# A change to a kernel

A Trainium2 kernel in Tile. Each change is traced through the code before it is run; then its result is given, and at the end why.

## The inputs

From the reference program:

~~~python
D_MODEL = 1024
BATCH = 1
SEQ = 256
DEPTH = 1
CTX_LEN = 256
GRID_W = 64
N_HEADS = 8
HEAD_DIM = 64
D_ATTN = N_HEADS * 2 * HEAD_DIM
D_HYENA = D_MODEL
SHORT_CONV = 3
FILTER_EMB = 33
FILTER_ORDER = 64
DECAY_TARGET = 1e-2
FAST_DECAY_PCT = 0.3
SLOW_DECAY_PCT = 1.5
D_FF = 2816
ROPE_THETA = 10000.0
Q_BLOCK = 128
N_MOD = 9
N_PROJ = 3 * D_HYENA + 3 * D_ATTN + 2 * D_MODEL
SPLITS = (3 * D_HYENA, 3 * D_HYENA + D_ATTN, 3 * D_HYENA + 2 * D_ATTN, 3 * D_HYENA + 3 * D_ATTN)
EPS = 1e-6
RWKV_HEAD = 64
RWKV_HEADS = 8
RWKV_DIM = RWKV_HEADS * RWKV_HEAD
W_LORA = 64
A_LORA = 64
G_LORA = 128
DECAY_SCALE = math.exp(-0.5)
LNX_EPS = 64e-5
ATT_HEADS = 8
ATT_KV_HEADS = 2
ATT_HEAD = 64
ATT_DIM = ATT_HEADS * ATT_HEAD
KV_DIM = ATT_KV_HEADS * ATT_HEAD
WINDOW = 128
BLOCK = 128
NEG_INF = -1e30
N_EXPERTS = 16
CAPACITY_FACTOR = 2
EXPERT_FF = 1024
NORM_EPS = 1e-6
RWKV_COLS = 3 * RWKV_DIM + G_LORA + 2 * W_LORA + 2 * A_LORA
_drawn_inputs = setup_inputs
def setup_inputs(seed=0):
    out = dict(first_inputs(seed))
    for name, value in second_inputs(seed + 1).items():
        if name != "x":
            out[name + "_2"] = value
    return out
def setup_inputs(seed=0):
    import zlib
    import numpy as np
    out = dict(_drawn_inputs(seed))
    spreads = {}
    factors = {'norm_g': 3.218,
     'hy_conv_b': 47.46,
     'filt_b1': 5.152,
     'filt_b2': 4.894,
     'filt_b3': 3.166,
     'filt_freq': 8.0,
     'lambda_q1': 5.025,
     'lambda_k1': 7.134,
     'subln_g': 92.349,
     'w_up_f_2': 3.54,
     'w_up_b_2': 3.886,
     'k_k_2': 200.0,
     'ln_x_b_2': 7.825,
     'attn_sink_2': 14.864,
     'a_up_f_2': 2.703,
     'a_up_b_2': 2.935,
     'k_a_2': 3.783,
     'ln_x_w_2': 2.955}
    for name, (base, spread) in spreads.items():
        noise = np.random.default_rng([zlib.crc32(name.encode()), seed]).standard_normal(out[name].shape)
        drawn = base * np.exp(spread * noise) if base else spread * noise
        out[name] = jnp.asarray(drawn.astype(out[name].dtype))
    for name, factor in factors.items():
        out[name] = (out[name] * factor).astype(out[name].dtype)
    return out
~~~

## The kernel

This version passes the check below. Parts that the changes do not touch are left out, as marked.

~~~python
import itertools
import math
from contextlib import ExitStack
import numpy as np
import concourse.bass as bass
import concourse.tile as tile
from concourse import mybir
F32 = mybir.dt.float32
F32R = mybir.dt.float32r
BF16 = mybir.dt.bfloat16
U32 = mybir.dt.uint32
I32 = mybir.dt.int32
# ... lines 13 to 17 left out
D = 1024
KT = 8
FF = 2816
FF_PARTS = (4, 4, 4, 4, 2, 4)
EPS = 1e-6
TWO_PI_HI = 6.28125
TWO_PI_LO = 2.0 * math.pi - 6.28125
ROUND = 12582912.0
DECAY = math.exp(-0.5)
# ... lines 27 to 35 stand in the diff
    ("c", 8), ("c_ctx", 8), ("b_ada", 72), ("norm_g", 48), ("hy_conv_w", 72), ("hy_conv_b", 24),
    ("hy_bias", 8), ("subln_g", 1), ("norm_mix_g_2", 8), ("mu_prev_2", 15), ("mu_next_2", 15),
    ("a0_f_2", 4), ("a0_b_2", 4), ("k_k_2", 4), ("k_a_2", 4), ("r_k_2", 4), ("ln_x_w_2", 4), ("ln_x_b_2", 4),
    ("norm_ffn_g_2", 8),
]
_PVO = {}
_n = 0
for _name, _w in _PV:
# ... lines 44 to 46 left out
class Net:
    def __init__(self, tc, A, out, tap=None):
# ... lines 49 to 52 left out
        self.psum_pool("ps1", mm=3, at=3, aux=2)
# ... lines 54 to 60 left out
        self.junk = self.cst.tile([128, 1], F32, name="junk")
        self.eps = self.cst.tile([128, 1], F32, name="eps")
        nc.vector.memset(self.eps, EPS)
    def pool(self, name, bufs, space=None, side=None, es=None):
# ... lines 65 to 75 left out
        self.ps = self.pool(name, 1, space=PSUM, es=self.psx)
    def pt(self, tag, shape):
        return self.ps.tile(shape, F32, name=tag, tag=tag, bufs=self.banks[tag])
# ... lines 79 to 81 left out
    def mm(self, shape):
        return self.pt("mm", shape)
    def at(self, shape):
        return self.pt("at", shape)
    def aux(self, shape):
        return self.pt("aux" if "aux" in self.banks else "a0", shape)
# ... lines 88 to 93 left out
    def weights(self, src, ring=False):
        nc = self.nc
        kt, cols = src.shape[1:]
        raw = self.raw_tile() if ring else self.wp.tile([128, kt, cols], F32, name="raw", tag="raw", bufs=self.n_raw)
        nc.sync.dma_start(out=raw, in_=src)
# ... lines 99 to 101 left out
        for k in range(0, kt, n):
            self.split(raw[:, k:k + n], hi[:, k:k + n], lo[:, k:k + n])
# ... lines 104 to 107 left out
    def mm3(self, ps, w, x, first, last):
# ... lines 109 to 111 left out
        nc.tensor.matmul(out=ps, lhsT=w[1], rhs=x[0], start=False, stop=last)
    def gemm(self, *args, **kw):
        for _ in self.gemm_steps(*args, **kw):
            pass
    def gemm_steps(self, src, x, n, consume, c0=0, c1=None, steps=1, ring=False):
        i = 0
        for c in range(c0, src.shape[0] if c1 is None else c1):
            hi, lo = self.weights(src[c], ring)
            kt, w = src.shape[2:]
            for m in range(w // 128):
                ps = self.mm([128, n])
                s = slice(m * 128, m * 128 + 128)
                for k in range(kt):
                    self.mm3(ps, (hi[:, k, s], lo[:, k, s]), (x[0][:, k, :], x[1][:, k, :]), k == 0, k == kt - 1)
                    if k < kt - 1 and (k + 1) % (kt // steps) == 0:
# ... lines 127 to 130 left out
    @staticmethod
    def run(steps):
        for _ in steps:
            pass
    @staticmethod
    def weave(main, side, per=1):
        for _ in main:
            for _ in range(per):
# ... lines 139 to 145 stand in the diff
    def rstd(self, parts):
        nc = self.nc
        r = self.wk.tile([128, 1], F32, name="rstd", tag="rstd", bufs=6)
        if parts.shape[-1] > 1:
            nc.vector.tensor_reduce(out=r, in_=parts, axis=AX.X, op=ALU.add)
            parts = r
        nc.scalar.activation(out=r, in_=parts, func=AF.Sqrt, scale=1.0 / D, bias=self.eps)
        nc.vector.reciprocal(out=r, in_=r)
        return r
    def stats(self, n=1):
        return [self.wk.tile([128, 4], F32, name="stat", tag="stat", bufs=8) for _ in range(n)]
    def diagonal(self, col, pool=None):
        d = (pool or self.wk).tile([128, 128], F32, name="diag", tag="diag", bufs=4 if pool else DIAG)
        self.nc.vector.tensor_scalar(out=d, in0=self.ident, scalar1=col, scalar2=None, op0=ALU.mult)
        return d
    def row(self, a, pool, tag):
        nc = self.nc
        out = []
        for n in range(2):
            out.append(pool.tile([128, 512], F32, name="row", tag=tag, bufs=2))
            ps = self.aux([128, 512])
# ... lines 167 to 172 left out
        for tt, d in enumerate(diag):
            self.nc.tensor.matmul(out=ps[:, tt * 128:tt * 128 + 128], lhsT=s[tt][:, k * 128:k * 128 + 128], rhs=d, start=True, stop=True)
    def ada_start(self):
        nc = self.nc
        self.sc = self.wk.tile([128, 8, 2], F32, name="sc")
        for v, nm in enumerate(("c", "c_ctx")):
            nc.scalar.activation(out=self.sc[:, :, v], in_=self.p(nm, 0, 8), func=AF.Silu)
        self.mods = self.wk.tile([128, 72, 2], F32, name="mods")
        self.nlam = self.wk.tile([128, 1], F32, name="nlam")
    def ada_raw(self, chunk, q, half, pool, bufs):
        raw = pool.tile([128, 4, 256], F32, name="araw", tag="araw", bufs=bufs)
        self.nc.sync.dma_start(out=raw, in_=self.A["w_ada"][chunk * 4 + q, :, half * 4:half * 4 + 4, :])
        return raw
    def ada_pe(self, chunk, q, pool):
        nc = self.nc
        ps = self.at([2, 256])
        for half in range(2):
            raw = self.ada_raw(chunk, q, half, pool, 10)
            for k in range(4):
                nc.tensor.matmul(out=ps, lhsT=self.sc[:, half * 4 + k, :], rhs=raw[:, k, :], start=(half + k == 0),
                                 stop=(half * 4 + k == 7))
        row = pool.tile([2, 256], F32, name="arow", tag="arow", bufs=2)
        nc.vector.tensor_copy(out=row, in_=ps)
        pc = self.mm([128, 2, 2])
        for m in range(2):
            nc.tensor.matmul(out=pc[:, m, :], lhsT=row[:, m * 128:m * 128 + 128], rhs=self.ident[0:2, 0:2], start=True, stop=True)
# ... lines 199 to 205 stand in the diff
            for v, acc in enumerate(accs):
                ps = self.aux([128, 2])
                for m in range(2):
                    nc.tensor.matmul(out=ps[:, m:m + 1], lhsT=acc[:, m * 128:m * 128 + 128], rhs=self.ones[:, 0:1],
                                     start=True, stop=True)
                o = chunk * 8 + q * 2
                nc.vector.tensor_tensor(out=self.mods[:, o:o + 2, v], in0=ps, in1=self.p("b_ada", o, 2), op=ALU.add)
# ... lines 213 to 219 stand in the diff
                        if half + k == 0:
                            nc.vector.tensor_scalar(out=acc, in0=raw[:, k, :], scalar1=c, scalar2=None, op0=ALU.mult)
                        else:
                            nc.vector.scalar_tensor_tensor(out=acc, in0=raw[:, k, :], scalar=c, in1=acc, op0=ALU.mult, op1=ALU.add)
                if half and late:
                    finish(*late.pop())
                yield
            late.append((chunk, q, accs))
        finish(*late.pop())
        yield
    def pre_coef(self, v, g, scale):
        a = self.wk.tile([128, 8], F32, name="coef", tag="coef", bufs=2)
        self.nc.vector.scalar_tensor_tensor(out=a, in0=self.mods[:, scale * 8:scale * 8 + 8, v], scalar=1.0,
                                            in1=self.p("norm_g", g * 8, 8), op0=ALU.add, op1=ALU.mult)
        return a
    def post_row(self, pool, tag, v, g, gate, factor):
        a = self.wk.tile([128, 8], F32, name="coef", tag="coef", bufs=2)
# ... lines 237 to 249 stand in the diff
    def prenorm(self, s, v, g, shift, scale, squares, h):
        nc = self.nc
        a = self.pre_coef(v, g, scale)
        diag = [self.diagonal(self.rstd(squares[tt][:, 0:2])) for tt in range(2)]
        yield
        for k in range(KT):
            ps = self.at([128, T])
            self.turned(ps, s, k, diag)
            t = self.wk.tile([128, T], F32, name="nt", tag="nt", bufs=3)
# ... lines 259 to 265 left out
    def ffn_hidden(self, l, h, y, n, pl, side=iter(())):
# ... lines 267 to 269 left out
        for part, nt in enumerate(FF_PARTS):
            hid = [pl.tile([128, nt, n], F32R, name=f"hid{i}", tag=f"hid{i}") for i in "hl"]
            for j in range(0, nt, 2):
# ... lines 273 to 275 left out
                for i, w in enumerate((wg, wu)):
                    for m in range(2):
                        ps = self.pt(("mm", "at")[i], [128, n])
# ... lines 279 to 284 left out
                        else:
                            nc.vector.tensor_tensor(out=a[m], in0=a[m], in1=ps, op=ALU.mult)
                            self.split(a[m], hid[0][:, j + m, :], hid[1][:, j + m, :])
                        next(side, None)
            done += nt
            if part == len(FF_PARTS) - 1:
                return hid
            for c in range(2):
                w = self.weights(self.A[f"w_ff_out{l}{part}"][c])
                for tt in range(n // 128):
                    ps = self.out_tile(hid, w, tt)
                    o = y[:, tt, c * 512:c * 512 + 512]
                    if part == 0:
                        nc.scalar.copy(out=o, in_=ps)
                    else:
                        nc.vector.tensor_tensor(out=o, in0=o, in1=ps, op=ALU.add)
                    next(side, None)
    def out_tile(self, hid, w, tt):
        ps = self.mm([128, 512])
        n = hid[0].shape[1]
        t = slice(tt * 128, tt * 128 + 128)
# ... lines 306 to 320 stand in the diff
        self.wk_es = ExitStack()
        self.wk = self.pool("wk", 1, side="left", es=self.wk_es)
        self.sx = self.cst.tile([128, 2, D], F32, name="sx")
        self.xs = [self.sx[:, tt, :] for tt in range(2)]
        self.weight_pool(3, 2)
        self.filt_es = ExitStack()
        pf = self.pool("filt", 1, side="left", es=self.filt_es)
        self.h_es = ExitStack()
        hp = self.pool("h", 1, side="right", es=self.h_es)
        pair = lambda: [hp.tile([128, KT, 2 * T], F32R, name=f"h{q}", tag=f"h{q}") for q in "hl"]
        self.pair = pair
        cut = [slice(0, T), slice(T, 2 * T)]
        part = lambda x, i: [q[:, :, cut[i]] for q in x]
        self.u = pf.tile([128, KT, T], F32, name="u")
        self.x1 = [pf.tile([128, T], F32, name=f"x1{m}") for m in range(2)]
        es = ExitStack()
        pl = self.pool("ffn0", 1, es=es, side="right")
        yt = pl.tile([128, 4, D], F32, name="y")
        y = yt.rearrange("p a d -> p (a d)").rearrange("p (k t) -> p k t", k=KT)
# ... lines 340 to 345 stand in the diff
            for i, q in enumerate((1, 0)):
                self.ada_pe(q, 0, tmp)
                nc.sync.dma_start(out=(self.sx, ctx)[i], in_=self.A["xc"][i])
            for i in range(2):
                sums = self.stats(2)
                for tt in range(2):
                    for n in range(2):
                        self.square_sum(x[2 * i + tt][:, n * 512:n * 512 + 512], sums[tt][:, n:n + 1], n + tt == 0)
                diag += [self.diagonal(self.rstd(st[:, 0:2]), tmp) for st in sums]
            h = pair()
            for q in range(4):
                for k in (2 * q, 2 * q + 1):
                    ps = self.mm([128, 2 * T])
                    self.turned(ps, x, k, diag)
                    if k % 2:
# ... lines 361 to 369 stand in the diff
                                               op0=ALU.add, op1=ALU.mult)
                for j in range(2):
                    k = 2 * q + j
                    for i in range(2):
                        t = self.wk.tile([128, T], F32, name="nt", tag="nt", bufs=3)
                        nc.scalar.activation(out=t, in_=y[:, k, cut[i]], func=AF.Identity, scale=a[:, j, i:i + 1],
                                             bias=self.mods[:, k, i:i + 1])
                        self.split(t, h[0][:, k, cut[i]], h[1][:, k, cut[i]])
        pl = self.pool("ffn0h", 1, es=es, side="right")
        items = [(ch, q, 2 if ch < 5 else 1) for ch in range(2, 9) for q in range(4)]
        h3 = pf.tile([64, T], F32, name="h3")
        side = itertools.chain(self.ada_steps(items, pl), self.filter_mlp(pl, h3), self.filters(pl, pf, h3))
        hid = self.ffn_hidden(0, h, yt, 2 * T, pl, side)
        for _ in side:
            pass
        ctx = []
        for tt in range(2):
            ctx.append(pl.tile([128, D], F32, name="ctx", tag="araw", bufs=2))
            nc.sync.dma_start(out=ctx[tt], in_=self.A["xc"][1, :, tt])
# ... lines 389 to 402 stand in the diff
        for _ in side:
            pass
        es.close()
    def filters(self, pl, pf, h3):
        dft = [self.dft_table(pl, i) for i in range(2)]
        self.tcol = pl.tile([128, 2], F32, name="tcol")
        self.nc.scalar.dma_start(out=self.tcol, in_=self.A["tcol"])
        self.hy = [([pf.tile([128, 2, 512], F32, name=f"K{i}{n}") for i in "rs"], pf.tile([128, 4], F32, name=f"rn{n}"))
                   for n in range(2)]
        yield
        for n in range(4):
            yield from self.hyena_filter(pl, h3, n, dft)
    def dft_table(self, pl, i, eng=None):
        raw = pl.tile([128, 2, T], F32, name="dftr", tag="dec", bufs=1)
        self.nc.scalar.dma_start(out=raw, in_=self.A["dft"][:, i])
        t = [pl.tile([128, 2, T], F32R, name=f"dft{i}{q}") for q in "hl"]
        self.split(raw, t[0], t[1], eng)
        return t
    def filter_mlp(self, pl, h3):
        nc = self.nc
        tmp = lambda nm: pl.tile([128, 256], F32, name=nm, tag=nm, bufs=1)
        f = pl.tile([128, 2, 256], F32, name="w4", tag="w4").rearrange("p a b -> p (a b)")[0:64, 0:208]
        nc.scalar.dma_start(out=f, in_=self.A["fpk"])
        z = tmp("habs0")[0:33]
        nc.scalar.dma_start(out=z, in_=self.A["zT"])
        a, n = tmp("habs1")[0:64], tmp("delta")[0:64]
        h = z
        for i in range(3):
            ps = self.aux([64, T])
# ... lines 432 to 440 left out
            h = tmp("dec")[0:64] if i < 2 else h3
            nc.scalar.activation(out=h, in_=a, func=AF.Sin)
            yield
        pr = tmp("delta")[0:64, 0:2]
# ... lines 445 to 447 left out
        ps = self.aux([128, 2])
        nc.tensor.matmul(out=ps, lhsT=self.ones[0:64, :], rhs=pr, start=True, stop=True)
        e = tmp("habs1")[:, 0:2]
# ... lines 451 to 454 left out
    def hyena_filter(self, pl, h3, n, dft):
# ... lines 456 to 458 left out
        part = lambda nm: [pl.tile([128, 2, 256], F32R, name=f"{nm}{i}", tag=f"{nm}{i}") for i in "hl"]
        tmp = lambda nm: pl.tile([128, 256], F32, name=nm, tag=nm, bufs=1)
        hp, hm = part("ya"), part("yb")
        dl = tmp("delta")
# ... lines 463 to 465 left out
        ab = []
        for mt in range(2):
            dec = tmp("dec")
            nc.scalar.activation(out=dec, in_=dl, func=AF.Exp, scale=self.tcol[:, mt:mt + 1])
            ps = self.aux([128, 2, 256])
# ... lines 471 to 475 left out
            a, b = tmp(f"habs{mt}"), tmp("hsum")
# ... lines 477 to 479 left out
            ab.append(a)
            for dst, op in ((hp, ALU.add), (hm, ALU.subtract)):
                b = tmp("hsum")
# ... lines 483 to 487 left out
        psn = self.aux([128, 2])
        for j in range(2):
            for mt in range(2):
                nc.tensor.matmul(out=psn[:, j:j + 1], lhsT=ab[mt][:, j * 128:j * 128 + 128], rhs=self.ones[:, 0:1],
# ... lines 492 to 494 left out
        for ft in range(2):
            ps = self.aux([128, 2, 256])
# ... lines 497 to 505 left out
    def hyena_conv(self, pl, n, dft, u, ypre):
# ... lines 507 to 509 left out
        part = lambda nm: [pl.tile([128, 2, 512], F32R, name=f"{nm}{i}", tag=f"{nm}{i}") for i in "hl"]
        ut = part("ut")
        for tt in range(2):
# ... lines 513 to 561 left out
    def mixer_z(self, g):
# ... lines 563 to 569 left out
        yield from self.gemm_steps(self.A["w_in"], hx, T, keep, 4 + g, 5 + g)
        yield from self.gemm_steps(self.A["w_in"], hx, T, mul, 8 + g, 9 + g)
    def mixer(self):
# ... lines 573 to 576 left out
        with ExitStack() as es:
            pl = self.pool("mix", 1, es=es, side="right")
            yh = [pl.tile([128, KT, T], F32R, name=f"yh{i}", tag=f"yh{i}") for i in "hl"]
            with ExitStack() as es2:
# ... lines 581 to 587 left out
                for g in range(2, 4):
                    self.weave(self.mixer_z(g), convs[0], 2)
                side = itertools.chain(*convs)
                self.weave(self.gemm_steps(w, hx, T, lambda m, ps: self.short_conv(ps, m, x0[:, m, :]), 0, 4), side, 2)
                for _ in side:
# ... lines 593 to 600 left out
            o = [p2.tile([128, KT, T], F32R, name=f"o{i}") for i in "hl"]
# ... lines 602 to 606 left out
            values = lambda: [pa.tile([128, 4, 256], F32R, name=f"v{q}", tag=f"v{q}", bufs=2) for q in "hl"]
            def kvq(g, kk, qq, v):
                hi, lo = self.weights(w[16 + g])
                for m in range(2):
# ... lines 611 to 616 left out
                    t = [pa.tile([128, 2 * T], F32R, name=f"k{q}", tag=f"k{q}", bufs=3) for q in "hl"]
# ... lines 618 to 621 left out
                def q_done(m, ps):
                    t = [pa.tile([128, T], F32R, name=f"q{q}", tag=f"q{q}", bufs=3) for q in "hl"]
                    self.rope(pa, ps, rope[:, 0:2, :], t[0], t[1])
                    qq.append(t)
                yield from self.gemm_steps(w, hx, T, q_done, 12 + g, 13 + g)
# ... lines 627 to 636 left out
            for g in range(4):
                kk, qq, v = [], [], []
                self.weave(kvq(g, kk, qq, v), side)
                for _ in side:
# ... lines 641 to 643 left out
            for _ in range(2):
                for q in "hl":
# ... lines 646 to 649 left out
            self.weave(self.gemm_steps(w, hx, T, gates_done, 24, 32), side, 1)
            for _ in side:
# ... lines 652 to 656 left out
            def da_done(m, ps):
                t = self.wk.tile([128, T], F32, name="da", tag="nt", bufs=3)
# ... lines 659 to 664 left out
            row = self.post_row(pl, "row", 0, 3, 5, 1.0)
            sums = self.stats(2)
            for c in range(4):
                hi, lo = self.weights(self.A["w_o"][c])
                o = slice(c * 256, c * 256 + 256)
                for tt in range(2):
                    ps = self.mm([128, 256])
                    t = slice(tt * 128, tt * 128 + 128)
                    for k in range(KT):
                        self.mm3(ps, (mix[0][:, k, t], mix[1][:, k, t]), (hi[:, k, :], lo[:, k, :]), k == 0, k == KT - 1)
# ... lines 675 to 680 stand in the diff
        self.weight_pool(4, 3)
        with ExitStack() as es:
            pl = self.pool("ffn1", 1, es=es, side="right")
            h = [pl.tile([128, KT, T], F32R, name=f"h{q}") for q in "hl"]
            self.run(self.prenorm(self.xs, 0, 4, 6, 7, self.squares, h))
            y = pl.tile([128, 2, D], F32, name="y")
# ... lines 687 to 695 stand in the diff
        psq = self.aux([128, 2, T])
        for m in range(2):
            q, k = qq[m], kk[m]
            pT = [pa.tile([128, 4, T], F32R, name=f"pT{i}", tag=f"pT{i}", bufs=2) for i in "hl"]
            for qt in range(2):
                st = pa.tile([128, 4], F32, name="st", tag="st", bufs=4)
                p = []
                for mp in range(2):
# ... lines 704 to 725 left out
            sq = self.wk.tile([128, T], F32, name="sq", tag="nt", bufs=3)
            nc.scalar.activation(out=sq, in_=raw_o[:, m, :], func=AF.Square)
            nc.tensor.matmul(out=psq[:, m, :], lhsT=self.ones, rhs=sq, start=True, stop=True)
# ... lines 729 to 734 left out
    def plain_norm(self, s, squares, g, h):
        nc = self.nc
        diag = [self.diagonal(self.rstd(squares[tt][:, 0:2])) for tt in range(2)]
        for k in range(KT):
            ps = self.pt(("a0", "a1")[k % 2], [128, T])
# ... lines 740 to 743 left out
    def block2(self):
        nc = self.nc
        A = self.A
        self.psum_pool("ps2", mm=2, a0=2, a1=2, a2=1, a3=1)
# ... lines 748 to 750 left out
        h = [ph.tile([128, KT, T], F32R, name=f"h2{q}") for q in "hl"]
        gates = ph.tile([128, 16, T], F32, name="gates")
        self.weight_pool(2, 2)
        with ExitStack() as es2:
# ... lines 755 to 759 left out
            with ExitStack() as es3:
# ... lines 761 to 765 left out
                self.plain_norm(self.xs, self.squares, self.p("norm_mix_g_2", 0, 8), h)
# ... lines 767 to 778 left out
                self.weave(self.gemm_steps(A["w2_rkv"], h, T, shift(4), 4, 8), side, 2)
                side = itertools.chain(side, self.rwkv_keys(ur))
                self.weave(self.gemm_steps(A["w2_rkv"], h, T, shift(8), 8, 12), side, 2)
                side = itertools.chain(side, self.rwkv_values(ur))
                self.weave(self.gemm_steps(A["w2_rkv"], h, T, shift(0), 0, 4), side, 2)
                for _ in side:
# ... lines 785 to 803 left out
        self.raw = self.pool("moe_raw", 1, side="right", es=self.raw_es)
# ... lines 805 to 814 left out
        with ExitStack() as es2:
            pr = self.pool("proj", 1, es=es2, side="right")
            mg = [pr.tile([128, KT, T], F32R, name=f"mg{q}") for q in "hl"]
# ... lines 818 to 829 left out
            self.logits = lg = [self.pt(f"a{tt}", [128, 16]) for tt in range(2)]
            def logits(c, tt):
                ps = self.pt(f"a{2 + tt}", [128, 2, 128])
# ... lines 833 to 837 left out
                sq = pr.tile([128, T], F32, name="sq2", tag="sq2", bufs=2)
                nc.scalar.activation(out=sq, in_=x, func=AF.Square, accum_out=self.ss[:, tt, c:c + 1])
                if c + tt == 0:
                    nc.scalar.activation(out=self.junk, in_=sq[:, 0:1], func=AF.Sqrt)
# ... lines 842 to 879 left out
    def rwkv_rates(self, pr, ul):
# ... lines 881 to 889 left out
        for d in range(2):
            r = slice(64 * d, 64 * d + 64)
            for tt in range(2):
                ps = self.pt("a1", [128, 512])
# ... lines 894 to 897 left out
        for p in range(4):
            for d in range(2):
                r = slice(64 * d, 64 * d + 64)
                ps = self.pt("a1", [128, T])
# ... lines 902 to 905 left out
    def rwkv_keys(self, ur):
        nc = self.nc
        kk = self.kkn
        for p in range(4):
            nc.vector.tensor_scalar(out=kk[:, p, :], in0=ur[:, 4 + p, :], scalar1=self.p("k_k_2", p), scalar2=None, op0=ALU.mult)
            sq = self.wk.tile([128, T], F32, name="sq", tag="nt", bufs=3)
            nc.scalar.activation(out=sq, in_=kk[:, p, :], func=AF.Square)
            ps = self.pt("a0", [128, T])
            nc.tensor.matmul(out=ps, lhsT=self.rc[:, 4, :], rhs=sq, start=True, stop=True)
            t = self.wk.tile([128, T], F32, name="nt", tag="nt", bufs=3)
# ... lines 916 to 920 left out
    def rwkv_values(self, ur):
        nc = self.nc
        for p in range(4):
            ps = self.pt("a2", [128, 4, 64])
# ... lines 925 to 930 left out
    def lanes(self, pl, ur, q, kv, fill):
        nc = self.nc
        slots = []
        for i in range(4):
            L = {"i": i}
# ... lines 936 to 938 left out
            for nm in ("ab", "ak", "hb", "hk", "bt", "kt"):
                L[nm] = pl.tile([128, 4, 64], F32, name=f"{nm}{i}")
            for nm, shape in (("W", [128, 2, T]), ("kr", [128, 2, T]), ("Wv", [128, T]), ("t0", [128, T]), ("t1", [128, T]),
# ... lines 942 to 947 left out
        def step():
            nonlocal done
            for _ in fill:
                done += 1
                break
        def attend(L, j):
# ... lines 954 to 957 left out
            yield from self.banded(L, j, q, kv)
# ... lines 959 to 965 left out
        while jobs or any(active):
            for i in range(4):
                if active[i] is None and jobs and n >= 4 * i:
                    active[i] = jobs.pop(0)(slots[i])
                if active[i] is not None:
                    try:
                        next(active[i])
# ... lines 973 to 981 left out
    def lane(self, L, p, d, ur):
        nc = self.nc
        r64 = self.r64
        PS = lambda shape: self.pt(f"a{L['i']}", shape)
        c4 = lambda x: x.rearrange("p (c t) -> p c t", c=4)
        W, kr, Wv, t0, t1 = (L[x] for x in ("W", "kr", "Wv", "t0", "t1"))
        kb, rb = c4(kr[:, 0, :]), c4(kr[:, 1, :])
        bb, kh, ab, ak, hb, hk, bt, kt = (L[x] for x in ("bb", "kh", "ab", "ak", "hb", "hk", "bt", "kt"))
        wl, wm, f = L["sm"][:, 0:4], L["sm"][:, 4:8], L["sm"][:, 8:12]
        last = 63 if d == 0 else 0
        ps = PS([128, 2, T])
        for tt in range(2):
# ... lines 994 to 998 left out
        nc.scalar.activation(out=wm, in_=ps[:, 1, 63 - last::64], func=AF.Exp, scale=DECAY)
        nc.vector.tensor_copy(out=wl, in_=W[:, 0, last::64])
# ... lines 1001 to 1007 left out
        nc.vector.tensor_tensor(out=t0, in0=a, in1=kk, op=ALU.mult)
        yield
        nc.vector.tensor_tensor(out=t0, in0=t0, in1=Wv, op=ALU.mult)
# ... lines 1011 to 1013 left out
        for dst, src in ((bb, t0), (kh, t1)):
# ... lines 1015 to 1017 left out
        for src, strict, incl in ((bb, ab, hb), (kh, ak, hk)):
# ... lines 1019 to 1021 left out
            for q, dst in ((0, strict), (1, incl)):
                m = r64[:, 2 * d + q, :].unsqueeze(1).broadcast_to([128, 4, 64])
                nc.vector.tensor_tensor(out=dst, in0=ps[:, :, q, :], in1=m, op=ALU.mult)
                if dst is ab:
                    nc.vector.tensor_tensor(out=ab, in0=ab, in1=r64[:, 4, :].unsqueeze(1).broadcast_to([128, 4, 64]), op=ALU.add)
# ... lines 1027 to 1036 left out
        ps = PS([128, 2, 4, 64])
# ... lines 1038 to 1045 left out
        yield from self.inverse(L, d)
        TT = c4(W[:, 1, :])
        Z, U = c4(Wv), c4(t0)
# ... lines 1049 to 1068 left out
        ps = PS([128, 4, 64])
# ... lines 1070 to 1079 left out
    def mm_heads(self, ps, w, x, start=True, stop=True):
        for r in HEADS:
            self.nc.tensor.matmul(out=ps[r], lhsT=w[r], rhs=x[r], start=start, stop=stop)
    def inverse(self, L, d):
        nc = self.nc
        PS = lambda: self.pt(f"a{L['i']}", [128, 4, 64])
        c4 = lambda x: x.rearrange("p (c t) -> p c t", c=4)
        mask = lambda i: self.r64[:, i, :].unsqueeze(1).broadcast_to([128, 4, 64])
        ab, N, NT, P = L["ab"], c4(L["W"][:, 0, :]), c4(L["W"][:, 1, :]), c4(L["Wv"])
# ... lines 1089 to 1095 left out
        nc.vector.tensor_tensor(out=P, in0=ab, in1=mask(5), op=ALU.mult)
        nc.vector.tensor_reduce(out=cp, in_=P.rearrange("p u (b t) -> p u t b", b=8), axis=AX.X, op=ALU.add)
        X = L["t0"].rearrange("p (u s t) -> p u s t", u=4, s=8)
        nc.vector.tensor_tensor(out=X, in0=cp.unsqueeze(2).broadcast_to([128, 4, 8, 8]),
                                in1=self.d8.unsqueeze(1).unsqueeze(3).broadcast_to([128, 4, 8, 8]), op=ALU.mult)
        ps = self.pt(f"a{L['i']}", [128, 4, 8, 8])
# ... lines 1102 to 1116 left out
        ps = self.pt(f"a{L['i']}", [64, 4, 128])
# ... lines 1118 to 1122 left out
        for level in range(3):
            nc.vector.tensor_tensor(out=P, in0=products(ab, N), in1=mask(6 + level), op=ALU.mult)
# ... lines 1125 to 1129 left out
    def rwkv_out(self, L, p, ur):
        nc = self.nc
        rc = self.rc
        PS = lambda shape: self.pt(f"a{L['i']}", shape)
# ... lines 1134 to 1139 left out
        sq = L["t0"].rearrange("p (c t) -> p c t", c=4)
        nc.scalar.activation(out=sq, in_=y, func=AF.Square)
        nc.vector.tensor_reduce(out=var, in_=sq, axis=AX.X, op=ALU.add)
# ... lines 1143 to 1146 left out
        ps = PS([128, T])
# ... lines 1148 to 1151 left out
        t, b = L["t0"], L["t1"]
# ... lines 1153 to 1159 left out
        ps = PS([128, T])
# ... lines 1161 to 1163 left out
        ps = PS([128, T])
# ... lines 1165 to 1174 left out
    def banded_values(self, pl, kv, L):
        nc = self.nc
        ps = self.pt(f"a{L['i']}", [128, 2, 128])
        for tt in range(2):
            nc.tensor.transpose(out=ps[:, tt, :], in_=kv[:, 1, tt * 128:tt * 128 + 128], identity=self.ident)
        nc.scalar.copy(out=self.v2, in_=ps)
    def banded(self, L, j, q, kv):
        nc = self.nc
        PS = lambda shape: self.pt(f"a{L['i']}", shape)
# ... lines 1184 to 1214 left out
    def moe(self):
        nc = self.nc
        A = self.A
        es = ExitStack()
        pm = self.pool("moe", 1, es=es, side="right")
        x4 = self.x4
        E, CAP = 16, 32
        col = pm.tile([128, 2, 8], F32, name="col")
        self.sp = self.pool("moe_split", 1, es=es, side="left")
        self.raw2 = self.pool("moe_raw2", 1, es=es, side="left")
# ... lines 1225 to 1232 stand in the diff
            nc.scalar.activation(out=self.junk, in_=ss[:, 1, 0:1], func=AF.Exp, scale=-1.0)
            nc.vector.reciprocal(out=ss[:, 0, :], in_=ss[:, 1, :])
            ss = ss[:, 0, :]
            st = pr.tile([128, 2, 2], F32, name="rst")
            for tt in range(2):
                nc.vector.tensor_reduce(out=st[:, 0, tt:tt + 1], in_=self.logits[tt], axis=AX.X, op=ALU.max, negate=True)
            nc.vector.tensor_tensor(out=st[:, 0, :], in0=st[:, 0, :], in1=ss, op=ALU.mult)
            aff = pr.tile([128, 2, E], F32, name="aff")
# ... lines 1241 to 1244 left out
            last = nc.vector.tensor_tensor(out=aff, in0=aff, in1=st[:, 1, :].unsqueeze(2).broadcast_to([128, 2, E]), op=ALU.mult)
            self.busy(WARM[4])
# ... lines 1247 to 1258 left out
            for tt in range(2):
                hf = pr.tile([128, D], F32, name="hf", tag=("P2", "hf")[tt])
                for p in range(4):
                    if p % 2 == 0:
                        s = slice(p * 256, p * 256 + 512)
                        with self.tc.issue_after(last.ins) if tt else ExitStack():
                            nc.vector.tensor_scalar(out=hf[:, s], in0=x4[:, tt, s], scalar1=ss[:, tt:tt + 1], scalar2=None, op0=ALU.mult)
                    self.split(hf[:, p * 256:p * 256 + 256], h[p][:, 0, tt], h[p][:, 1, tt], nc.gpsimd)
            P = pr.tile([128, 2, 4, E, 8], F32R, name="P2", tag="P2")
            rows = {}
            def gather(p, rds):
                if p not in rows:
                    rows[p] = [self.pt(tag, [128, 4, E, 8]) for tag in (("mm", "mm"), ("a0", "a0"), ("a1", "a1"), ("a2", "a3"))[p]]
# ... lines 1272 to 1276 left out
                                stop=(q + tt == 2)))
            for rd in range(4):
                s = slice(rd * 8, rd * 8 + 8)
                nc.vector.max(out=val[:, s], in_=at)
                nc.vector.max_index(out=iu[:, s], in_max=val[:, s], in_values=at)
                if rd < 3:
                    nc.vector.match_replace(out=at, in_to_replace=val[:, s], in_values=at, imm_value=-1.0)
                nc.vector.tensor_copy(out=top[:, 0, s], in_=iu[:, s])
# ... lines 1285 to 1293 stand in the diff
                    for tt in range(2):
                        nc.scalar.activation(out=d[:, tt], in_=ps, func=AF.Abs, bias=self.iota[:, T + 2 + tt:T + 3 + tt])
                    nc.scalar.activation(out=P[:, :, rd], in_=d, func=AF.Relu, scale=-1.0, bias=self.ones[:, 0:1])
                else:
                    for tt in range(2):
                        nc.vector.tensor_scalar(out=P[:, tt, rd], in0=ps, scalar1=self.iota[:, T + tt:T + tt + 1], scalar2=None,
                                                op0=ALU.is_equal)
            for p in (1, 2):
# ... lines 1302 to 1309 left out
            ps = self.pt("a2", [64, 16])
            nc.tensor.transpose(out=ps, in_=top.rearrange("p a s -> p (a s)"), identity=self.ident[0:16, 0:16])
            nc.vector.tensor_copy(out=tc, in_=ps)
            ps = self.pt("a3", [128, 2, 16])
# ... lines 1314 to 1318 left out
        self.psum_pool("psm", eps=3, pt=1, acc00=1, acc01=1, acc10=1, acc11=1)
        pe = self.pool("experts", 1, es=es, side="left")
        acc = [[self.pt(f"acc{tt}{n}", [128, 512]) for n in range(2)] for tt in range(2)]
        gus = {}
        yss = {}
        def gate_up(e):
# ... lines 1325 to 1329 left out
            for m, nm in enumerate(("exp_w_gate_2", "exp_w_up_2")):
                yield from self.expert_mm(A[nm], e, lambda k: xe[:, k], gu[HEADS[m]])
        def hidden(e):
            gu = gus.pop(e)
            pt = self.pt("pt", [128, KT, 2, CAP])
            for f in range(KT):
                nc.tensor.matmul(out=pt[:, f], lhsT=gu[:, f * 128:f * 128 + 128], rhs=self.stack[:, 0:2 * CAP], start=True, stop=True)
            a = pe.tile([128, KT, CAP], F32, name="ea", tag="ea")
            nc.scalar.activation(out=a, in_=pt[:, :, 0, :], func=AF.Silu)
            if e == E - 1:
                nc.scalar.activation(out=self.junk, in_=self.ones[:, 0:1], func=AF.Sqrt, bias=a[:, 0, 0:1])
            nc.vector.tensor_tensor(out=a, in0=a, in1=pt[:, :, 1, :], op=ALU.mult)
            hid = pe.tile([128, KT, 2, CAP], F32R, name="ehid", tag="ehid", bufs=BUFS)
            self.split(a, hid[:, :, 0, :], hid[:, :, 1, :])
            return hid
# ... lines 1345 to 1360 left out
        def begin(s, *tags):
            sums[s.start] = [self.pt(tag, [128, 256]) for tag in tags]
            for tt in range(2):
                nc.tensor.matmul(out=sums[s.start][tt], lhsT=self.ident, rhs=x4[:, tt, s], start=True, stop=False)
        def finish(q, s):
            for tt in range(2):
                ps = sums[s.start][tt]
                nc.tensor.matmul(out=ps, lhsT=sc[:, tt * 128:tt * 128 + 128], rhs=yss[7][:, s], start=False, stop=True)
                nc.scalar.activation(out=sq[:, 0:s.stop - s.start], in_=ps, func=AF.Square, accum_out=self.ss[:, tt, q:q + 1])
                nc.vector.tensor_tensor(out=x4[:, tt, s], in0=ps, in1=gfin[:, s], op=ALU.mult)
        self.run(gate_up(0))
        for e in range(E):
            if e + 1 < E:
                ahead = gate_up(e + 1)
                next(ahead)
# ... lines 1376 to 1382 left out
            hid = hidden(e)
            self.run(ahead)
            down = self.expert_mm(A["exp_w_down_2"], e, lambda k: hid[:, k], yss[e // 2][HEADS[e % 2]], e == E - 1)
            if e + 1 < E:
                self.run(down)
        sc = slots(7)
        gfin, sq = [self.raw_tile().rearrange("p k c -> p (k c)") for _ in range(2)]
        nc.gpsimd.dma_start(out=gfin, in_=A["gfin"][0:1].partition_broadcast(128))
        sums = {0: [acc[0][0], acc[1][0]]}
        parts = slice(0, 512), slice(512, 768), slice(768, 1024)
        begin(parts[1], "pt", "eps")
        begin(parts[2], "acc01", "acc11")
        for n, _ in enumerate(down):
# ... lines 1396 to 1403 left out
        nc.scalar.activation(out=r, in_=r, func=AF.Sqrt, scale=1.0 / D, bias=self.eps)
        nc.vector.reciprocal(out=r, in_=r)
        for s in (slice(0, 512), slice(512, 1024)):
            x = x4[:, 0, s]
            nc.vector.tensor_scalar(out=x, in0=x, scalar1=r[:, 0:1], scalar2=None, op0=ALU.mult)
            nc.sync.dma_start(out=self.out[0, 0:128, s], in_=x)
            x = x4[:, 1, s]
            nc.scalar.activation(out=x, in_=x, func=AF.Copy, scale=r[:, 1:2])
# ... lines 1412 to 1419 stand in the diff
        n = next(self.count) - RAW - 12
        pool, bufs = (self.raw, RAW) if n < 0 or n % (RAW + RAW2) >= RAW2 else (self.raw2, RAW2)
        return pool.tile([128, 4, 256], F32, name="raw", tag="raw", bufs=bufs)
    def expert_mm(self, src, e, x, out, last=False):
        nc = self.nc
        for n in range(4):
            ps = self.pt("eps", [64, 256])
            k0 = 0
            for kt in LAST if last and n == 3 else (4, 4):
                raw = self.raw_tile()[:, 0:kt, :]
                nc.sync.dma_start(out=raw, in_=src[4 * e + n][:, k0:k0 + kt, :])
                hi = self.sp.tile([128, 4, 256], F32R, name="whi", tag="whi", bufs=NSPLIT)
                lo = self.sp.tile([128, 4, 256], F32R, name="wlo", tag="wlo", bufs=NLOW)
                self.split(raw, hi[:, 0:kt], lo[:, 0:kt])
# ... lines 1434 to 1453 left out
def layout(inputs):
    I = {k: np.asarray(v) for k, v in inputs.items()}
# ... lines 1456 to 1541 left out
def kernel(**inputs):
    import concourse.bacc as bacc
    from concourse.bass_utils import run_bass_kernel_spmd
    nc = bacc.Bacc("TRN2", target_bir_lowering=False, num_devices=1)
    arrays = {k: np.ascontiguousarray(v) for k, v in layout(inputs).items()}
    aps = {k: nc.dram_tensor(k, v.shape, mybir.dt.from_np(v.dtype), kind="ExternalInput").ap() for k, v in arrays.items()}
# ... lines 1548 to 1552 left out
~~~

## The check

Each version is built for the chip and then run in the instruction-level simulator with its race detector on. The run must end, and the outputs must be finite and agree with the reference within bounds. A version can fail by a data race, a semaphore race, a deadlock, NaN or inf, wrong values, a read of memory that it has not written, or a refusal by the build. The simulator fills memory that was never written with NaN and refuses most reads of bytes that still belong to an earlier tile. Tile gives a tile its slot at its first write; tiles of one tag take their slots in the order in which the code first writes them, while other ready work may be reordered; a deadlock over slots is found when the kernel is built. The race detector takes semaphore waits and drains, with what follows from them, as order. Queue order serves between TensorE's matmuls and transposes, except in the row-tile case below; on another engine it does not order a compute instruction's write after an earlier compute instruction's read, whatever the distance. It also counts as data races, when nothing orders them, two engines on one PSUM bank and 32-partition quadrant, reads included; two matmuls from different row tiles of one tiling mode into one bank and quadrant; and two Pool instructions in which different Q7 cores both read or both write the same 16 partitions, the cores being counted from each operand's start partition. A wait on an engine's compute instruction covers its earlier compute instructions. Most reads of SBUF or PSUM bytes last written under another tensor's name are refused, padding included.

## Change 1, to the kernel above

~~~diff
--- before.py
+++ after.py
@@ -27,9 +27,12 @@
 RAW, RAW2, NSPLIT, NLOW = 27, 8, 3, 3
 BUFS = 1
 DIAG = 2
+SQJ = 1
+START = 9
+ADA, ADAN = ((1, 3), (0, 3)), (1, 2, 2, 0)
 CUT = 512
 LAST = 4, 2, 2
-WARM = 7, 2, 2, 0, 4
+WARM = 4, 4, 0, 8, 4
 FILL, FILL_RATE = 4, 0.3
 HEADS = (slice(0, 64), slice(64, 128))
 _PV = [
@@ -139,7 +142,7 @@
                 next(side, None)
     def square_sum(self, x, out, table=False):
         nc = self.nc
-        junk = self.wk.tile([128, 512], BF16, name="sqj", tag="sqj", bufs=1)
+        junk = self.wk.tile([128, 512], BF16, name="sqj", tag="sqj", bufs=SQJ)
         nc.scalar.activation(out=junk[:, 0:x.shape[-1]], in_=x, func=AF.Square, accum_out=out)
         if table:
             nc.scalar.activation(out=self.junk, in_=junk[:, 0:1], func=AF.Sqrt)
@@ -199,7 +202,7 @@
         o = chunk * 8 + q * 2
         nc.vector.tensor_tensor(out=self.mods[:, o:o + 2, :], in0=pc,
                                 in1=self.p("b_ada", o, 2).unsqueeze(2).broadcast_to([128, 2, 2]), op=ALU.add)
-    def ada_steps(self, items, pool):
+    def ada_steps(self, items, pool, bufs=2):
         nc = self.nc
         late = []
         def finish(chunk, q, accs):
@@ -213,7 +216,7 @@
         for chunk, q, nv in items:
             accs = [pool.tile([128, 256], F32, name="acc", tag="acc", bufs=4) for _ in range(nv)]
             for half in range(2):
-                raw = self.ada_raw(chunk, q, half, pool, 2)
+                raw = self.ada_raw(chunk, q, half, pool, bufs)
                 for v, acc in enumerate(accs):
                     for k in range(4):
                         c = self.sc[:, half * 4 + k, v:v + 1]
@@ -237,13 +240,13 @@
         self.nc.vector.scalar_tensor_tensor(out=a, in0=self.mods[:, gate * 8:gate * 8 + 8, v], scalar=factor,
                                             in1=self.p("norm_g", g * 8, 8), op0=ALU.mult, op1=ALU.mult)
         return self.row(a, pool, tag)
-    def postnorm(self, s, y, sums, squares):
-        nc = self.nc
-        for tt in range(2):
+    def postnorm(self, s, y, sums, squares, which=(0, 1)):
+        nc = self.nc
+        for tt in which:
             r = self.rstd(sums[tt])
             for n in range(2):
                 c = slice(n * 512, n * 512 + 512)
-                nc.vector.scalar_tensor_tensor(out=s[tt][:, c], in0=y[:, tt, c], scalar=r, in1=s[tt][:, c], op0=ALU.mult, op1=ALU.add)
+                nc.vector.scalar_tensor_tensor(out=s[tt][:, c], in0=y[tt][n], scalar=r, in1=s[tt][:, c], op0=ALU.mult, op1=ALU.add)
                 if squares:
                     self.square_sum(s[tt][:, c], squares[tt][:, n:n + 1])
                 yield
@@ -306,15 +309,15 @@
         for k in range(n):
             self.mm3(ps, (hid[0][:, k, t], hid[1][:, k, t]), (w[0][:, k, :], w[1][:, k, :]), k == 0, k == n - 1)
         return ps
-    def ffn_last(self, w, hid, y, t0, row, sums):
-        nc = self.nc
-        for c in range(2):
-            for tt in range(2):
+    def ffn_last(self, w, hid, y, t0, row, sums, out):
+        nc = self.nc
+        for tt in range(2):
+            for c in range(2):
                 ps = self.out_tile(hid, w[c], t0 + tt)
                 o = y[:, t0 + tt, c * 512:c * 512 + 512]
                 nc.vector.tensor_tensor(out=o, in0=o, in1=ps, op=ALU.add)
                 self.square_sum(o, sums[tt][:, c:c + 1], c + tt == 0)
-                nc.vector.tensor_tensor(out=o, in0=o, in1=row[c], op=ALU.mult)
+                nc.vector.tensor_tensor(out=out[tt][c], in0=o, in1=row[c], op=ALU.mult)
                 yield
     def first_ffn(self):
         nc = self.nc
@@ -340,6 +343,8 @@
         self.ada_start()
         with ExitStack() as es2:
             tmp = self.pool("start", 1, es=es2, side="right")
+            self.warm(tmp)
+            self.busy(START)
             ctx = tmp.tile([128, 2, D], F32, name="ctx")
             x = self.xs + [ctx[:, tt, :] for tt in range(2)]
             diag = []
@@ -361,9 +366,13 @@
                         nc.scalar.copy(out=y[:, k, :], in_=ps)
                     else:
                         nc.vector.tensor_copy(out=y[:, k, :], in_=ps)
-                if q:
-                    self.ada_pe(1, q, tmp)
-                    self.ada_pe(0, q, tmp)
+                for i in (1, 0):
+                    if (i, q) not in ADA and q:
+                        self.ada_pe(i, q, tmp)
+                if q == 0:
+                    steps = self.ada_steps([(*x, 2) for x in ADA], tmp, 10)
+                for _ in range(ADAN[q]):
+                    next(steps, None)
                 a = self.wk.tile([128, 2, 2], F32, name="coef", tag="coef", bufs=2)
                 nc.vector.scalar_tensor_tensor(out=a, in0=self.mods[:, 8 + 2 * q:10 + 2 * q, :], scalar=1.0,
                                                in1=self.p("norm_g", 2 * q, 2).unsqueeze(2).broadcast_to([128, 2, 2]),
@@ -389,14 +398,15 @@
         def norms(i, sums):
             s = (self.xs, ctx)[i]
             sq = self.stats(2)
-            yield from self.postnorm(s, yt[:, 2 * i:2 * i + 2, :], sums, sq)
+            yield from self.postnorm(s, out[i], sums, sq)
             yield from self.prenorm(s, i, 2, 3, 4, sq, part(self.h, i))
         w = [self.weights(self.A[f"w_ff_out0{len(FF_PARTS) - 1}"][c]) for c in range(2)]
         sums = self.stats(4)
-        self.run(self.ffn_last(w, hid, yt, 0, self.post_row(pl, "act", 0, 1, 2, 0.5), [x[:, 0:2] for x in sums[0:2]]))
+        out = [[[pl.tile([128, 512], F32, name="ym", tag=f"y{j}{k}") for k in "hl"] for j in "ab"] for _ in range(2)]
+        self.run(self.ffn_last(w, hid, yt, 0, self.post_row(pl, "act", 0, 1, 2, 0.5), [x[:, 0:2] for x in sums[0:2]], out[0]))
         self.h = pair()
         row = self.post_row(pl, "act", 1, 1, 2, 0.5)
-        self.weave(norms(0, [x[:, 0:2] for x in sums[0:2]]), self.ffn_last(w, hid, yt, 2, row, [x[:, 0:2] for x in sums[2:4]]))
+        self.weave(norms(0, [x[:, 0:2] for x in sums[0:2]]), self.ffn_last(w, hid, yt, 2, row, [x[:, 0:2] for x in sums[2:4]], out[1]))
         side = norms(1, [x[:, 0:2] for x in sums[2:4]])
         for g in range(2):
             self.weave(self.mixer_z(g), side, 4)
@@ -675,6 +685,7 @@
                     self.square_sum(ps, sums[tt][:, c:c + 1], c + tt == 0)
                     nc.vector.tensor_tensor(out=y[:, tt, o], in0=ps, in1=row[c // 2][:, c % 2 * 256:c % 2 * 256 + 256], op=ALU.mult)
             self.squares = self.stats(2)
+            y = [[y[:, tt, c * 512:c * 512 + 512] for c in range(2)] for tt in range(2)]
             self.run(self.postnorm(self.xs, y, sums, self.squares))
         self.h_es.close()
     def second_ffn(self):
@@ -687,9 +698,14 @@
             hid = self.ffn_hidden(1, h, y, T, pl)
             w = [self.weights(self.A[f"w_ff_out1{len(FF_PARTS) - 1}"][c]) for c in range(2)]
             sums = [x[:, 0:2] for x in self.stats(2)]
-            self.run(self.ffn_last(w, hid, y, 0, self.post_row(pl, "row", 0, 5, 8, 0.5), sums))
+            out = [[pl.tile([128, 512], F32, name=f"ym{tt}{c}") for c in range(2)] for tt in range(2)]
+            last = self.ffn_last(w, hid, y, 0, self.post_row(pl, "row", 0, 5, 8, 0.5), sums, out)
             self.squares = self.stats(2)
-            self.run(self.postnorm(self.xs, y, sums, self.squares))
+            for _ in range(3):
+                next(last)
+            self.run(self.postnorm(self.xs, out, sums, self.squares, [0]))
+            self.run(last)
+            self.run(self.postnorm(self.xs, out, sums, self.squares, [1]))
     def attend(self, pa, qq, kk, v, g, o):
         nc = self.nc
         raw_o = pa.tile([128, 2, T], F32, name="rawo", tag="rawo", bufs=1)
@@ -1225,8 +1241,7 @@
         self.left = None
         with ExitStack() as es2:
             pr = self.pool("route", 1, es=es2, side="right")
-            self.idle = pr.tile([128, 512], BF16, name="idle")
-            nc.gpsimd.memset(self.idle, 1.0)
+            self.warm(pr)
             ss = pr.tile([128, 2, 2], F32, name="rr")
             nc.vector.tensor_reduce(out=ss[:, 0, :], in_=self.ss, axis=AX.X, op=ALU.add)
             nc.scalar.activation(out=ss[:, 1, :], in_=ss[:, 0, :], func=AF.Sqrt, scale=1.0 / D, bias=self.eps)
@@ -1285,9 +1300,12 @@
                 sel = sels[rd % 2]
                 nc.vector.tensor_tensor(out=sel, in0=top[:, 0, s].unsqueeze(1).broadcast_to([16, E, 8]),
                                         in1=self.slotmask.rearrange("p (e s) -> p e s", e=E), op=ALU.mult)
-                self.busy(WARM[rd])
+                if rd == 0:
+                    self.busy(WARM[3])
                 ps = self.pt(("a2", "a3")[rd % 2], [128, E, 8])
                 self.tc.keep_in_program_order(nc.tensor.matmul(out=ps, lhsT=self.ones[0:16, :], rhs=sel, start=True, stop=True))
+                if rd < 3:
+                    self.busy(WARM[rd])
                 if rd == 2:
                     gather(0, slice(0, 2))
                 if rd < 3:
@@ -1412,8 +1430,11 @@
             nc.scalar.dma_start(out=self.out[0, 128:256, s], in_=x)
         es.close()
         self.raw_es.close()
+    def warm(self, pool):
+        self.idle = pool.tile([128, 512], BF16, name="idle")
+        self.nc.gpsimd.memset(self.idle, 1.0)
     def busy(self, n):
-        ps = self.pt("a0", [128, 512])
+        ps = self.aux([128, 512])
         for _ in range(n):
             self.tc.keep_in_program_order(self.nc.tensor.matmul(out=ps, lhsT=self.idle[:, 0:128], rhs=self.idle, start=True, stop=True))
     def raw_tile(self):
~~~

### Trace

1. The hunks in order.
- Constants: `SQJ = 1`, `START = 9`, `ADA = ((1,3),(0,3))`, `ADAN = (1,2,2,0)`, `WARM = 4,4,0,8,4`.
- `square_sum`: `bufs=SQJ`, still 1.
- `ada_steps`: new argument `bufs` for tag `araw`.
- `postnorm`: argument `which`; reads `y[tt][n]`.
- `ffn_last`: `tt` becomes the outer loop; the product goes to `out[tt][c]`.
- `first_ffn` start: `warm(tmp)` and `busy(9)` into PSUM tag `aux`.
- q loop: `mods` for (1,3) and (0,3) come from `ada_steps` in pool `tmp` (tags `araw`, `acc`, `aux`).
- `first_ffn` end: eight `ym` tiles [128,512] F32 under tags `yah`, `yal`, `ybh`, `ybl` of `pl`.
- `mixer`: `y` becomes nested lists of views.
- `second_ffn`: four `ym` tiles; `postnorm` split around `ffn_last`.
- `moe`: `warm(pr)`; `busy` calls moved around the `sel` matmul.
- `warm` is new; `busy` takes `self.aux`.

2. Is `busy(9)` legal and fed? `nc.gpsimd.memset(self.idle, 1.0)` writes all of an SBUF bf16 tile. The matmuls have lhsT [128,128], rhs [128,512] and an F32 output of 512 columns, one bank. `ps1` has `aux=2`, so the tag exists. In `ps2` there is no `aux` bank, so `aux()` returns tag `a0`, the old tag. The tile has writers only, a form `moe` already builds.

3. Is `mods` written before it is read? `ada_steps` has items (1,3,2) and (0,3,2). The yields: half 0 of (1,3), half 1 of (1,3), half 0 of (0,3), half 1 of (0,3) with `finish(1,3)`, then `finish(0,3)`. That is five yields, and ADAN sums to 1+2+2+0 = 5.
- q=0: next 1; reads columns 8:10 and 0:2, written by `ada_pe(q, 0, tmp)` earlier.
- q=1: `ada_pe(1,1)`, `ada_pe(0,1)` write 10:12 and 2:4; nexts 2 and 3.
- q=2: `ada_pe` writes 12:14 and 4:6; nexts 4 and 5 write 14:16 and 6:8 for v = 0 and 1.
- q=3: both items are in ADA; the reads of 14:16 and of columns 6, 7 follow the finishes.
Every column has its writer first. `for x in ADA` is a comprehension variable and leaves the outer `x` alone; the loop variable `i` is reassigned before its next use.

4. Do the tags in `tmp` fit? `ada_pe` uses `araw` with bufs 10 and the new call passes 10, the same count. Each raw tile is read in the step that loads it. `acc` has four tiles and four slots. The growth is 4 × 1 KiB for `acc` plus 1 KiB for `idle`. Pool `ffn0h` opens only after `start` closes; the total cannot be formed from the printed lines. PSUM `aux` runs busy tile, then four `finish` tiles, each read at once by the `tensor_tensor` into `mods`.

5. Do the `ym` tiles fit their tags? `hyena_filter` makes `part("ya")`, `part("yb")`, with tags `yah`, `yal`, `ybh`, `ybl` in `pl`, shape [128,2,256] F32R, 2048 bytes per partition. A `ym` tile is 512 × 4 = 2048 bytes, so no space is added. Neither call passes `bufs`, and the pool is `self.pool("ffn0h", 1, ...)`: one slot per tag. `out[i][tt][c]` maps tt to a/b and c to h/l. So `out[0][tt][c]` and `out[1][tt][c]` share one slot. The filters have been drained by `for _ in side: pass`, so `out[0]` waits only for finished readers, and each `ym` is written whole before it is read.

6. Is each `out[1]` write placed after the read of its `out[0]` partner? `weave` runs one main step, then one side step.
- Main 1 reads `out[0][0][0]` (`yah`); side 1 (tt=0, c=0) writes `out[1][0][0]` (`yah`).
- Main 2 reads `out[0][0][1]` (`yal`); side 2 writes `out[1][0][1]`.
- Main 3 reads `out[0][1][0]` (`ybh`); side 3 writes `out[1][1][0]`.
- Main 4 reads `out[0][1][1]` (`ybl`); side 4 writes `out[1][1][1]`.
With `tt` outer in both generators, the only reader of each slot stands before the next writer, so no cycle forms on these tags. The write after read on VectorE is ordered by the tile release, which Tile draws.

7. Do the `stat` slots hold in `first_ffn`? There are 8. The four start tiles are released by `rstd`. Then `sums` (4), `sq` of norms(0) (2) and `sq` of norms(1) (2) make eight. The allocation pattern is unchanged; only the first-write order of `sums[tt]` shifts, and it stays ascending. The `act` rows (bufs 2): the second `post_row` waits for the first `ffn_last`, which is complete in program order.

8. `second_ffn` by hand. Three `next(last)` run (0,0), (0,1), (1,0). `postnorm(..., [0])` reads `sums[0][:, 0:2]`, written by (0,0) and (0,1), and `out[0][0]`, `out[0][1]`, both written. `run(last)` does (1,1). `postnorm(..., [1])` then finds `sums[1]` columns 0 and 1 and `out[1][0..1]` written. `self.squares` is reassigned after `prenorm` has run on the old value. Live `stat` tiles are two sums and two squares. Names `ym00` to `ym11` give four distinct tags. Space grows by 8192 bytes in `ffn1`, whose `y` is 8 KiB and whose `hid` has n = 256; `weight_pool(4, 3)` and the rest are left out, so no total can be formed.

9. Are the values the same? `ffn_last` squares `o` after the add, and `out = o * row[c]`, the product that used to overwrite `o`. `postnorm` reads that product. In `mixer`, `y[:, tt, c*512:...]` is the slice the old code took. `table` is still true only at tt = c = 0. The VectorE path for (1,3) and (0,3) forms the same fp32 sums as `ada_pe`, adding `b_ada` at `o = chunk*8 + q*2`.

10. The `moe` busy calls. Old code, with WARM 7,2,2,0: a new `a0` tile at each rd = 0..3, the last one with no write. New code: rd=0 makes `busy(8)` before and `busy(4)` after the `sel` matmul, rd=1 `busy(4)`, rd=2 `busy(0)`, rd=3 none. The unwritten tile moves from rd=3 to rd=2, and it takes no slot. Could an `a0` slot cycle form? `a0` has two slots. `self.logits[0]` holds one until the softmax reads, which precede the loop. The busy tiles have only TensorE writers, so each is released once its matmuls end. `rows[1]` takes both `a0` slots in `gather(1, ...)`, which the printed `for p in (1, 2):` places after the rd loop; within the loop only `gather(0, ...)` on `mm` appears. The last written `a0` busy tile is at rd=1, earlier than the old rd=2. `keep_in_program_order` now puts the `sel` matmul ahead of its own round's `busy(4)` (rd=0 and rd=1) and behind the busy runs traced before it; for its slot a busy tile waits only on older `a0` tiles, whose uses are all traced before it. All these matmuls use full-row or separate tiles, so no bank is shared across row tiles.

11. Weighing. No certain fault appears. The riskiest new access is the write of `out[1][tt][c]` into the single slot of `out[0][tt][c]`. It is closed by the `tt`-outer order of `ffn_last` matching `postnorm` under `weave`, step for step. Next is the read of `mods` at q=3, closed by `ADAN` supplying all five steps by q=2. What remains is SBUF space: 5 KiB more in `start` and 8 KiB more in `ffn1`, which the printed lines cannot total. The forecast is a pass, with a refusal for space as the main alternative.

Verdict before the run: it passes the check (chance of passing: 77 in 100).

### Result

The version passed the check.

## Why change 1 passed

A near version read memory that it had not written, or went out of bounds:

~~~text
RuntimeError: Attempt to read data for sbuf tensor mods_93 (id: 17) accessed memory that's uninitialized
~~~

From that version to this one (the hunks that bear on the fault; 6 others are left out):

~~~diff
--- before.py
+++ after.py
@@ -28,7 +28,7 @@
 BUFS = 1
 DIAG = 2
+SQJ = 1
 START = 9
-ADAN = 1, 1, 1, 0
-ADA = ((1, 3), (0, 3))
+ADA, ADAN = ((1, 3), (0, 3)), (1, 2, 2, 0)
 CUT = 512
 LAST = 4, 2, 2
~~~

The riskiest place is the handoff of `mods` from the generator `ada_steps` to the q loop. `ADA = ((1, 3), (0, 3))` takes two items away from `ada_pe`, so only `finish` writes `mods` columns 14:16 and 6:8. `ada_steps` yields once per half, four times for two items, and once more after the last `finish`: five steps. `finish` for (1,3) is issued in step 4 and `finish` for (0,3) in step 5.

The rule comes from the code: a generator step that `next(steps, None)` never runs issues no instructions. With `ADAN` at `(1, 2, 2, 0)` the sum is 5, reached at q=2, ahead of the reads at q=3.

The near version had `ADAN = 1, 1, 1, 0`, three steps, so neither `finish` was issued. At q=3, `in0=self.mods[:, 8 + 2 * q:10 + 2 * q, :]` reads columns 14:16 and `bias=self.mods[:, k, i:i + 1]` reads columns 6 and 7, all unwritten. The message names `mods_93` as uninitialized but names no instruction; the first read is likely the `scalar_tensor_tensor` on 14:16. The old code was protected by `self.ada_pe(1, q, tmp)` and `self.ada_pe(0, q, tmp)` at q=3. On a chip those reads would take stale bytes as scale and shift (not run).

The trace in hindsight. The forecast was right. Step 3 decided it: five yields against 1+2+2+0 = 5, the count that the near version missed with three. Step 11 ranked this risk second, behind the shared `ym` slots, which step 6 closed correctly. Step 9 overstates "the same fp32 sums": `ada_steps` adds over `k` within each partition first and across partitions afterwards, so the terms match those of `ada_pe` but the order of addition does not; the pass shows the outputs stay within bounds.

Step 10 holds in "All these matmuls use full-row or separate tiles": the `sel` matmul has `lhsT=self.ones[0:16, :]`, 16 rows, and is covered by its separate tile. Its claim that the `a0` tiles and `gather` calls form no cycle rested on left-out lines of `moe`. Steps 4 and 8 left space open: 5 KiB in `start`, 8192 bytes in `ffn1`. The pass settles both and shows that the build found no slot cycle.

To carry over. When work moves from a direct call into a generator advanced by a counted `next(steps, None)`, count its yields including the one after the final write, and check that the count is reached before the first read of what it writes.
